# A change to a kernel

A Trainium2 kernel in raw Bass. Each change is traced through the code before it is run; then its result is given, and at the end why.

## The inputs

From the reference program:

~~~python
D_MODEL = 1024
BATCH = 1
SEQ = 256
DEPTH = 4
DEC_BATCH = 8
DEC_SEQ = 4
PAST_LEN = 2048
PAGE_SIZE = 128
N_MIXERS = 3
LAYER_MIXER = tuple(i % N_MIXERS for i in range(DEPTH))
N_GDN = LAYER_MIXER.count(0)
N_MLA = LAYER_MIXER.count(1)
N_MLSTM = LAYER_MIXER.count(2)
GDN_HEADS = D_MODEL // 128
GDN_DK = 128
GDN_DV = 128
GDN_CONV = 4
GDN_CHUNK = 64
GDN_QKV = GDN_HEADS * (2 * GDN_DK + GDN_DV)
GDN_Z = GDN_HEADS * GDN_DV
MLA_HEADS = D_MODEL // 128
MLA_NOPE = 128
MLA_ROPE = 64
MLA_V = 128
MLA_Q_RANK = 3 * D_MODEL // 8
MLA_KV_RANK = D_MODEL // 4
MLA_SCALE = (MLA_NOPE + MLA_ROPE) ** -0.5
ROPE_THETA = 10000.0
Q_BLOCK = 128
ML_HEADS = 4
ML_DK = D_MODEL // (2 * ML_HEADS)
ML_DV = D_MODEL // ML_HEADS
ML_CHUNK = 64
ML_QK = ML_HEADS * ML_DK
ML_V = ML_HEADS * ML_DV
D_FF = ((8 * D_MODEL // 3 + 127) // 128) * 128
EPS = 1e-6
kernel_name = 'hybrid_gdn_mla_mlstm_macaron_step'
~~~

The reference program's inputs, by name, type and shape:

~~~text
x_prompt: float32 [1, 256, 1024]
x_sample: float32 [8, 4, 1024]
state_gdn_S: float32 [2, 8, 8, 128, 128]
state_gdn_conv: float32 [2, 8, 3, 3072]
cache_mla_latent: float32 [1, 160, 128, 256]
cache_mla_rope: float32 [1, 160, 128, 64]
state_mlstm_C: float32 [1, 8, 4, 128, 256]
state_mlstm_n: float32 [1, 8, 4, 128]
state_mlstm_m: float32 [1, 8, 4]
page_table: int32 [8, 16]
norm_gains: float32 [4, 6, 1024]
w_ffn_up: float32 [4, 2, 1024, 5632]
w_ffn_down: float32 [4, 2, 2816, 1024]
gdn_w_in: float32 [2, 1024, 4112]
gdn_conv_w: float32 [2, 4, 3072]
gdn_a_log: float32 [2, 8]
gdn_dt_bias: float32 [2, 8]
gdn_norm_w: float32 [2, 128]
gdn_w_out: float32 [2, 1024, 1024]
mla_w_in: float32 [1, 1024, 704]
mla_q_norm: float32 [1, 384]
mla_kv_norm: float32 [1, 256]
mla_w_uq: float32 [1, 384, 1536]
mla_w_ukv: float32 [1, 256, 2048]
mla_w_out: float32 [1, 1024, 1024]
mlstm_w_in: float32 [1, 1024, 3080]
mlstm_i_bias: float32 [1, 4]
mlstm_f_bias: float32 [1, 4]
mlstm_w_out: float32 [1, 1024, 1024]
~~~

## The kernel

This version passes the check below. Parts that the changes do not touch are left out, as marked.

~~~python
from contextlib import ExitStack
import numpy as np
import concourse.bass as bass
from concourse import mybir
F32 = mybir.dt.float32
F32R = mybir.dt.float32r
I32 = mybir.dt.int32
ALU = mybir.AluOpType
ACT = mybir.ActivationFunctionType
AX = mybir.AxisListType
P = 128
D = 1024
KC = D // P
SEQ = 256
# ... lines 15 to 23 left out
CH = 64
# ... lines 25 to 33 left out
LV = 6
# ... lines 35 to 38 left out
def tables():
    def pack(items):
        cols, at, n = [], {}, 0
        for name, a in items:
# ... lines 43 to 46 left out
            cols.append(full)
        return np.concatenate(cols, axis=1), at
# ... lines 49 to 51 left out
    start_g = start_s | ((tok < SEQ) & (tok % CH == 0))
    start_m = start_s | (tok == 0)
    rows = lambda a: np.tile(a.astype(np.float32), (8, 1))
    ck, ci = np.arange(P)[:, None] % CH, np.arange(CH)[None, :]
# ... lines 56 to 59 left out
    gdn = [("mask", np.concatenate([add(ck <= ci), add(ck < ci)], axis=1)),
# ... lines 61 to 63 left out
           ("id2", (ck == ci).astype(np.float32)), ("sid", (st_k == st_i).astype(np.float32))]
    for l in range(1, LV):
# ... lines 66 to 75 left out
           ("eye", np.eye(LH, dtype=np.float32)), ("seq", np.tile(seqcol, (4, 1)))]
    half = ROPE // 2
    inv = (10000.0 ** (-np.arange(half, dtype=np.float32) / half)).astype(np.float32)
    pos = np.where(tok < SEQ, tok, PAST + (tok - SEQ) % NT).astype(np.float32)
    ang = (inv[:, None] * pos[None, :]).astype(np.float32)
    causal = np.where(i <= j, 0.0, NEG).astype(np.float32)
    own = np.full((NS, NB, NS), NEG, np.float32)
    for b in range(NB):
        for r in range(NS):
            own[r, b, b * NT:b * NT + r % NT + 1] = 0.0
    mla = [("cos", np.concatenate([np.cos(ang)] * 2)), ("sin", np.concatenate([-np.sin(ang), np.sin(ang)])),
           ("own", own.reshape(NS, NB * NS)), ("causal", np.concatenate([causal, 0 * causal, causal], axis=1)),
           ("fold", np.tile(np.eye(NS, dtype=np.float32), (4, 1))),
           ("norm", np.tile(np.array([[EPS * QR / D, EPS * KVR / D, EPS * EPS]], np.float32), (P, 1)))]
    base = [("ident", np.eye(P, dtype=np.float32)), ("turn", np.eye(P, CH, dtype=np.float32)), ("ones", np.ones((P, P), np.float32))]
    return {"c_base": pack(base), "c_gdn": pack(gdn), "c_mla": pack(mla), "c_mlstm": pack(mls)}
SIGNALS = {
# ... lines 93 to 103 stand in the diff
    "mla": dict(
        a_tab_in=32, a_pages_in=16, a_tok_out=96, a_lat_in0=512, a_lat_in1=512, a_lat_in2=512, a_lat_in3=512, a_wk_turned=4, a_css=2,
        a_k_done=4, a_v_done=4, a_ql_done=1, a_tok_turned=1, a_sc_done=8, a_p_turned=8,
        a_pv_done=8, a_own_done=1, a_lat_turned=80, a_ssc_done=8, a_sp_turned=8, a_spv_done=8, a_st_turned=1, a_c_turned=1,
        a_po_done=1, a_ol_done=1, a_ol_turned=1, a_so_done=1, a_so_turned=1, a_craw=3,
        a_csq=3, a_act_seq=2, a_croot=2, a_cq_hi=3, a_q_evac=4, a_v=4, a_ql=1, a_p=8, a_pt=8, a_o_hi=8,
        a_ev_a=40, a_ev_d=40, a_sp=8, a_spt=8, a_own_p=1, a_ce=1, a_wkt=4, a_cqn=3, a_ckv=1, a_cq_split=3, a_dve_seq=36,
        a_kr=1, a_q_cos=4, a_q=4, a_k=4, a_qz=1, a_qr2=1, a_olt=1, a_olf=2, a_s_hi=1,
        a_tok=1, a_pm=8, a_max=8, a_pn=8, a_o_low=8, a_o_split=1, a_own_m=1, a_own_s=1, a_smax=8,
        a_sol=8, a_cd=1, a_c=1, a_cb=2, a_po=1, a_so=1,
    ),
    "mlstm": dict(
        l_tab_in=80, l_c_in0=16, l_c_in1=16, l_c_in2=16, l_c_in3=16, l_c_out0=48, l_c_out1=64, l_rows_out=64,
        l_n_turned=2, l_col=1, l_sk=1, l_d=4, l_kk=4, l_ns=1, l_num=2, l_kt=2, l_cp=4, l_u=32, l_ot=5, l_zt=4,
        l_kq=4, l_v=4, l_o=6, l_o_normed=3, l_o_last=2, l_act_seq=1, l_lnp=1, l_lwi=1, l_colx=1, l_ws=1, l_w=4, l_hs=1, l_hn=8, l_cpe=4, l_sg=4,
        l_o_hi=6, l_n_out=1, l_c0_saved=16,
# ... lines 120 to 171 left out
def trunk(nc, a, subs):
# ... lines 173 to 187 left out
    def sem(name):
        name = place[here[0]][name][0] if name in place.get(here[0], {}) else name
        if name not in sems:
            sems[name] = ctx.enter_context(nc.semaphore(name))
        return sems[name]
    def before(name):
        return place[here[0]][name][1] if name in place.get(here[0], {}) else 0
    def once(eng, name, v):
        eng.wait_ge(sem(name), v + before(name))
    with ctx:
# ... lines 198 to 205 left out
        base = sb("base", [P, 2 * P + CH])
        ident, swapped, ones = base[:, 0:P], base[:, CH:CH + P], base[:, P + CH:2 * P + CH]
# ... lines 208 to 214 left out
        psum = ctx.enter_context(nc.psum_tensor("psum", [P, 8, 512], F32))
# ... lines 216 to 277 left out
        def act_split_half(act, u, part):
            half = slice(H * part, H * part + H)
# ... lines 280 to 291 left out
        def pe_unit(pe, u, outs, hi, lo, start, stop, i=0, ready=None, late=0, leave=None):
# ... lines 293 to 295 left out
            for m, out in enumerate(outs):
                if late and m == 1:
                    pe.wait_ge(ln_done, late)
                c = slice(m * P, min((m + 1) * P, n))
# ... lines 300 to 348 left out
        def pe_filled(pe, u, bank, count, cols=T):
            pe.wait_ge(hi_ready, u + 1)
            buf = w_hi[slot(u)]
            for _ in range(count):
                pe.matmul(psum[:, bank, 0:cols], buf[:, 0:P], buf[:, 256:256 + cols], start=True, stop=True)
# ... lines 354 to 387 left out
        first_half, last_half = slice(0, H), slice(H, KC)
# ... lines 389 to 508 left out
        def dve_update(dve, n):
            dve.wait_ge(r_ready, 2 * n + 2)
            t = sem("x_term")
            def chunk(i):
                w_ = KC // cuts(n + 1)
                c = slice(w_ * i, w_ * i + w_)
# ... lines 515 to 604 left out
        def dve_ffn(dve, n):
            u0, f0 = ubase[n], nffn[n] * PAIRS
            def pair(j, i, first=False, second=False):
# ... lines 608 to 623 left out
                sl = slice(2 * j, 2 * j + 2) if isinstance(i, int) else bass.ds(4 * i + 2 * j, 2)
# ... lines 625 to 641 left out
        SP, PE, ACTE, DVE, POOL = {"ffn": sp_ffn}, {"ffn": pe_ffn}, {"ffn": act_ffn}, {"ffn": dve_ffn}, {}
        token_tiles = [(slice(0, P), a["x_prompt"][0, 0:P, :], a["y_prompt"][0, 0:P, :]),
                       (slice(P, 2 * P), a["x_prompt"][0, P:2 * P, :], a["y_prompt"][0, P:2 * P, :]),
                       (slice(SEQ, T), a["x_sample"].rearrange("b t d -> (b t) d"),
# ... lines 646 to 653 left out
        if any(q[0] == "gdn" for q in subs):
# ... lines 655 to 664 left out
            ident_r, mask_r = carve_r("g_identr", [P, P]), carve_r("g_maskr", [P, 2 * CH])
# ... lines 666 to 675 left out
            M2 = [carve(f"g_m2{g}", [P, 4, 2, 2, CH]) for g in range(2)]
            B = [carve(f"g_b{g}", [P, 8, CH]) for g in range(2)]
            X = [carve(f"g_x{g}", [P, 8, CH]) for g in range(2)]
            XT = [carve(f"g_xt{g}", [P, 8, CH]) for g in range(2)]
# ... lines 680 to 693 left out
            R = [flat_f[:, 512 * g:512 * g + 512].rearrange("p (q i) -> p q i", q=8) for g in range(2)]
# ... lines 695 to 706 left out
            WT = nc.alloc_sbuf_tensor_at("g_wt", [P, 2, 2, 8, CH], F32, offset=free_at + 4 * karea)
            U = nc.alloc_sbuf_tensor_at("g_u", [P, 2, 2, 4, P], F32, offset=free_at + 4 * varea)
            KQM = [[nc.alloc_sbuf_tensor_at(f"g_kqm{g}{q}", [P, 4, NB, 2, NS], F32,
                                            offset=split_at + 4 * UNIT * (NSPL * (1 - g) + q)) for q in range(NSPL)] for g in range(2)]
            xspare = [nc.alloc_sbuf_tensor_at(f"g_xn{q}", [P, KC * T], F32, offset=xn_at + 4 * KC * T * q) for q in range(2)]
            flat2 = lambda v: v[:].rearrange("p k t -> p (k t)")
            slots = [flat2(y), flat2(sq), xspare[0][:], xspare[1][:]]
            S0 = [slots[h // 2][:, h % 2 * 1024:h % 2 * 1024 + 1024].rearrange("p (b e) -> p b e", b=NB) for h in range(HG)]
            KDs, RHS, Ys, Os = (v[:, 2048:2304].rearrange("p (g e) -> p g e", g=2) for v in slots)
            q4 = qkv[:].rearrange("p (a h) t -> p a h t", a=3)
        def gt(name):
            o, n, r = table["c_gdn"][name]
            return gtab[0:r, o:o + n]
        rows8 = lambda r: y[0:HG, r, :]
        smp = lambda v: v[..., SEQ:T]
        tile = lambda p: slice(p * P, (p + 1) * P)
# ... lines 723 to 729 stand in the diff
        quarter = lambda q: slice(q * NS, (q + 1) * NS)
        def sp_gdn(sp, n):
            gi, u0 = subs[n][2], ubase[n]
            for u in range(u0, u0 + NRAW):
                sp_unit(sp, u)
            once(sp, "unit_used", u0)
            sp.dma_start(gtab[:], a["c_gdn"]).then_inc(sem("g_tab_in"), 16)
            sp.dma_start(gsm[:, 0:1], a["gdn_dt_bias"][gi].rearrange("(h o) -> h o", o=1)).then_inc(sem("g_tab_in"), 16)
            sp.dma_start(gsm[:, 1:2], a["gdn_a_log"][gi].rearrange("(h o) -> h o", o=1)).then_inc(sem("g_tab_in"), 16)
            sp.dma_start(crow[:], a["state_gdn_conv"][gi].rearrange("b j c -> (b j) c")).then_inc(sem("g_conv_in"), 16)
            for u in range(u0 + NRAW, u0 + 17 + 2):
                sp_unit(sp, u)
                if u == u0 + 10:
                    state_in(sp, gi, (2, 3))
            once(sp, "g_trow_ready", 6)
            sp.dma_start(a["gdn_conv_p"][gi, 0], trow[0:3, :]).then_inc(sem("g_conv_out"), 16)
            sp.dma_start(a["gdn_conv_s"][gi].rearrange("b j c -> (b j) c"), trow[3:27, :]).then_inc(sem("g_conv_out"), 16)
            sp.wait_ge(unit_used, u0 + 17)
# ... lines 748 to 754 stand in the diff
            once(sp, "g_d", 2)
            once(sp, "g_s1", 1)
            once(sp, "g_t", 1)
            state_in(sp, gi, (0,))
            once(sp, "g_t", 2)
            state_in(sp, gi, (1,))
            once(sp, "g_s5", 2)
            for u in range(u0 + 19, u0 + 21):
                sp_unit(sp, u)
            once(sp, "g_conv_out", 32)
            for g in (1, 0):
                for hh in range(4):
                    h = 4 * g + hh
                    once(sp, ("g_s_new", "g_s_odd")[hh % 2], 4 * (1 - g) + 3 + hh // 2)
                    sp.dma_start(a["gdn_S_s"][gi, :, h].rearrange("b d e -> d b e"), S0[h]).then_inc(sem(f"g_s_out{g}"), 16)
            once(sp, "g_s", 8)
# ... lines 771 to 777 left out
        def pool_gdn(pool, n):
# ... lines 779 to 788 left out
            once(pool, "g_colc", 1)
# ... lines 790 to 796 left out
            for g in (1, 0):
                pool.tensor_tensor(Ym[:, g], Ys[:, g, None, :].to_broadcast([P, NB, P]),
                                   gt("seq")[:, :, None].to_broadcast([P, NB, P]), ALU.mult).then_inc(sem("g_ym"), 1)
            once(pool, "g_s0d", 8)
            def added(k):
                g, half, hh = 1 - k // 8, k // 4 % 2, k % 4
                once(pool, "g_ssu_copied", k // 2 + 1)
# ... lines 804 to 822 left out
        def pe_gdn(pe, n):
            gi, u0 = subs[n][2], ubase[n]
            pe_enter(pe, n, [(0, psum[:, m, 0:T], tile(m)) for m in range(2)] + [(1, psum[0:32 + HG, 4, 0:T], slice(0, 32 + HG))])
            once(pe, "g_conv_in", 16)
            for k in range(3 * HG):
                last = pe.transpose(psum[:, 6 + k // 12, (k % 12) * 24:(k % 12) * 24 + 24],
                                    crow[:, k * P:(k + 1) * P], ident[0:24, 0:24])
            last.then_inc(sem("g_hist_turned"), 1)
            for t in range(1, GDN_TURNS):
                if t >= 2:
                    once(pe, "g_evac", t - 1)
                b = 2 * (t % 2)
                pe_unit(pe, u0 + 1 + t, [psum[:, b, 0:T], psum[:, b + 1, 0:T]], xn(xn_hi), xn(xn_lo), True, True)
                if 6 <= t < 10:
                    squares_summed(pe, t - 6)
                elif t == 10:
                    gate_cols(pe)
            z_tile(pe, n, 4)
            decays(pe, 0)
            products(pe, 0)
            decays(pe, 1)
            z_tile(pe, n, 5)
# ... lines 845 to 853 stand in the diff
            inverse_x(pe, 1)
            sample_pairs(pe)
            inverse_z(pe, 2)
            sample_small(pe, 0)
            inverse_x(pe, 2)
            turned(pe, 0)
            sample_small(pe, 1)
            inverse_z(pe, 3)
            turned(pe, 1)
            inverse_x(pe, 3)
            turned(pe, 2)
            sample_small(pe, 2)
            inverse_z(pe, 4)
            turned(pe, 3)
            sample_old(pe, n, 1)
            inverse_x(pe, 4)
            turned(pe, 4)
# ... lines 871 to 882 left out
            for k in range(6):
                if k == 4:
                    once(pe, "g_ssu_copied", 8)
# ... lines 886 to 892 left out
            for g in range(2):
                once(pe, "g_o_split", 3 * g + 3)
                for m in range(2):
                    out, c = psum[:, m, 0:T], slice(m * P, (m + 1) * P)
# ... lines 897 to 902 left out
        def squares_summed(pe, j):
# ... lines 904 to 906 left out
            for h in (2 * j, 2 * j + 1):
                for a_ in range(2):
                    out = psum[96:96 + HG, 7, 0:T] if a_ else psum[64:64 + 2 * HG, 6, 0:T]
                    last = pe.matmul(out, gt("pickcol")[:, (15 - h if a_ else 7 - h):23 - h], SQ[:, a_, h, :],
# ... lines 911 to 913 left out
        def gate_cols(pe):
            once(pe, "g_rows", 2)
            once(pe, "g_egx", 1)
            once(pe, "g_gate_read", 2)
            once(pe, "g_ssr", 1)
            stacked, pick = y[0:STACK, GG, :], ident[0:STACK, :].rearrange("r (k a h) -> r k a h", k=4, a=4)
            for p in range(2):
                pe.matmul(psum[:, 4, 64 * p:64 * p + 32], stacked[:, tile(p)], pick[:, :, 0:2, 0:4], start=True, stop=True)
                for e in range(2):
                    pe.matmul(psum[halves(e), 4, 64 * p + 32:64 * p + 64], stacked[:, chunk(p, 1 - e)], pick[:, :, 0:2, 4:8],
# ... lines 924 to 944 left out
        def tails_turned(pe, r):
# ... lines 946 to 948 left out
            for q in (2 * r, 2 * r + 1):
                if q >= 2:
                    once(pe, "g_trow_ready", q - 1)
# ... lines 952 to 954 left out
        def decays(pe, g):
            if g == 0:
                once(pe, "g_tabr", 1)
                once(pe, "g_evac", GDN_TURNS)
            else:
                once(pe, "g_colc", 1)
            for k in range(2):
                bank = psum[:, DBANK[g][k], :]
                pe.matmul(bank.rearrange("q (n i) -> q n i", n=4), ident_r[:], mask_r[:, None, :].to_broadcast([P, 4, 2 * CH]),
                          start=True, stop=False)
                for hh in range(2):
                    h = 4 * g + 2 * k + hh
                    for e in range(2):
                        rows = y[0:HG, GG:GG + 2, 0:SEQ].rearrange("h a (p t) -> h p a t", p=2)[:, :, :, halves(e ^ g)]
                        out = bank[halves(e), hh * 256:hh * 256 + 256].rearrange("q (p a i) -> q p a i", p=2, a=2)
                        last = pe.matmul(out, gt("eye")[:, h:h + 1].to_broadcast([HG, CH]), rows, start=False, stop=hh == 1)
            last.then_inc(sem("g_d"), 1)
        def products(pe, g):
            if g == 0:
                once(pe, "g_silu", 8)
            else:
                once(pe, "g_m2", 1)
            for hh in range(4):
                for p in range(2):
                    for e in range(2):
                        out = psum[halves(e), KQBANK[hh // 2], hh % 2 * 256 + p * P:hh % 2 * 256 + p * P + P]
# ... lines 981 to 983 left out
        def turned(pe, t):
            g, p, v = t // 4, t // 2 % 2, t % 2
            if t == 0:
                once(pe, "g_s_kv", 1)
# ... lines 988 to 990 left out
            elif t < 6:
                once(pe, "g_tk", t // 2 + 1)
            for hh in range(4):
                if g == 0:
                    last = pe.transpose(psum[:, TBANK[t], hh * P:(hh + 1) * P], q4[:, 1 + v, hh, tile(p)], ident)
                else:
                    for e in range(2):
                        last = pe.matmul(psum[halves(e), TBANK[t], hh * P:(hh + 1) * P], q4[:, 1 + v, 4 + hh, chunk(p, 1 - e)],
                                         ident, start=True, stop=True)
            last.then_inc(sem("g_t"), 1)
        def sample_pairs(pe):
# ... lines 1002 to 1005 left out
            for g in range(2):
                for hh in range(4):
                    out = psum[quarter(hh), 0, g * 64:g * 64 + 64].rearrange("q (a i) -> q a i", a=2)
                    pe.matmul(out, gt("eye")[:, 4 * g + hh:4 * g + hh + 1].to_broadcast([HG, NS]), smp(y[0:HG, GG:GG + 2, :]),
                              start=False, stop=g == 1)
            for g in range(2):
                for hh in range(4):
                    out = psum[quarter(hh), 0, P + g * 64:P + g * 64 + 64].rearrange("q (a i) -> q a i", a=2)
                    last = pe.matmul(out, smp(q4[:, 1, 4 * g + hh, :]), smp(q4[:, 0:2, 4 * g + hh, :]), start=True, stop=True)
            last.then_inc(sem("g_s1"), 1)
            for v in range(2):
                for g in range(2):
                    for hh in range(4):
                        c = 256 * v + g * P
                        last = pe.matmul(psum[quarter(hh), 1, c:c + P], smp(q4[:, 1 + v, 4 * g + hh, :]), ident,
                                         start=True, stop=True)
            last.then_inc(sem("g_s1"), 1)
# ... lines 1023 to 1033 stand in the diff
            for g in range(2):
# ... lines 1035 to 1058 stand in the diff
                for hh in range(4):
                    c = P * 2 + 64 * k + g * NS
                    lhsT = (XTs, Bs, Rs)[k]
                    rhs = (gt("sid")[quarter(hh), :], Xs[quarter(hh), g, :], XTs[quarter(hh), g, :])[k]
                    last = pe.matmul(psum[quarter(hh), 0, c:c + NS], lhsT[quarter(hh), g, :], rhs, start=True, stop=True)
            last.then_inc(sem(f"g_s{2 + k}"), 1)
        def sample_old(pe, n, g):
            once(pe, "g_kqm", 2 - g)
            once(pe, "g_s_xt2", 1)
            once(pe, f"g_s_in{g}", 64)
            for t in range(2):
                for b in range(NB):
                    for hh in range(4):
                        c = 256 * t + g * P
                        last = pe.matmul(psum[quarter(hh), 0, c:c + P], KQM[g][slot(ubase[n] + 16)][:, hh, b, t, :], S0[4 * g + hh][:, b, :],
                                         start=b == 0, stop=b == NB - 1)
            last.then_inc(sem("g_s5"), 1)
        def sample_solved(pe):
            once(pe, "g_s_rhs", 1)
            once(pe, "g_tv", 3)
            for g in range(2):
                for hh in range(4):
                    last = pe.matmul(psum[quarter(hh), 1, g * P:(g + 1) * P], XTs[quarter(hh), g, :], RHS[quarter(hh), g, :],
                                     start=True, stop=True)
            last.then_inc(sem("g_s6"), 1)
        def sample_output(pe):
            once(pe, "g_s_y", 1)
            for g in range(2):
                for hh in range(4):
                    last = pe.matmul(psum[quarter(hh), 1, 256 + g * P:256 + (g + 1) * P], M2s[quarter(hh), g, 0, :],
# ... lines 1089 to 1095 stand in the diff
                for hh in range(4):
                    for e in range(2):
                        last = pe.matmul(psum[halves(e), UBANK[g][p], hh * P:(hh + 1) * P],
                                         XT[g][halves(e), 2 * hh + p, :], Vb[halves(e), g, p, hh, :], start=True, stop=True)
                last.then_inc(sem("g_u"), 1)
            if g == 1:
                once(pe, "g_ue", 1)
            for hh in range(4):
                for p in range(2):
                    for e in range(2):
                        q = 2 * hh + p
                        last = pe.matmul(psum[:, WBANK[g][e], q * CH:(q + 1) * CH], Kb[halves(e), g, p, hh, :],
                                         XT[g][halves(e), q, :], start=True, stop=True)
                        if q == 7:
                            last.then_inc(sem("g_w"), 1)
        def sample_update(pe, ks):
            for k in ks:
# ... lines 1113 to 1116 left out
                else:
                    once(pe, ("g_s_new", "g_ssu_copied")[k % 2], k // 2)
                pe.matmul(psum[:, k % 2, :].rearrange("q (b e) -> q b e", b=4), KDs[quarter(hh), g, :],
                          Ym[quarter(hh), g, 4 * half:4 * half + 4, :], start=True, stop=True).then_inc(sem("g_ssu"), 1)
        def chain(pe, c):
# ... lines 1122 to 1125 left out
            else:
                once(pe, "g_s", 2 * c)
                for hh in range(4):
                    for g in range(2):
                        last = pe.matmul(psum[halves(e ^ g), SUBANK[g], hh * P:(hh + 1) * P], WT[:, g, e, 2 * hh + p, :],
                                         S[:, 4 * g + hh, :], start=True, stop=True)
                        if hh == 3:
                            last.then_inc(sem("g_ws"), 1)
                if c == 2:
                    once(pe, "g_qe", 2)
                for hh in range(4):
                    for g in range(2):
                        last = pe.matmul(psum[halves(e ^ g), QSBANK[g], hh * P:(hh + 1) * P], q4[:, 0, 4 * g + hh, chunk(p, e)],
                                         S[:, 4 * g + hh, :], start=True, stop=True)
                        if e == 1 and hh == 3:
                            last.then_inc(sem("g_qs"), 1)
                sample_update(pe, range(4 * c, 4 * c + 2))
                once(pe, "g_y", 2 * c)
            for hh in range(4):
                for g in range(2):
                    last = pe.matmul(psum[:, SUBANK[g], hh * P:(hh + 1) * P], KD[halves(e ^ g), g, p, hh, :],
                                     U[halves(e ^ g), g, p, hh, :], start=True, stop=True)
                    if hh == 3:
                        last.then_inc(sem("g_su"), 1)
            if c == 2:
                once(pe, "g_o", 2)
                once(pe, "g_ay_copied", 2)
            for hh in range(4):
                for g in range(2):
                    last = pe.matmul(psum[halves(e ^ g), AYBANK[g], hh * P:(hh + 1) * P], M2[g][halves(e ^ g), hh, p, 0, :],
                                     U[halves(e ^ g), g, p, hh, :], start=True, stop=True)
                    if e == 1 and hh == 3:
                        last.then_inc(sem("g_ay"), 1)
# ... lines 1159 to 1161 left out
        def outputs_turned(pe, k):
# ... lines 1163 to 1173 left out
            last.then_inc(sem("g_ot"), 1)
        def act_gdn(act, n):
# ... lines 1176 to 1209 left out
            def decay(g):
                once(act, "g_d", g + 1)
                for hh in range(4):
                    for p in range(2):
                        c = 8 * p + 4 * g + hh
                        last = act.activation(M2[g][:, hh, p].rearrange("q a i -> q (a i)"),
                                              psum[:, DBANK[g][hh // 2], hh % 2 * 256 + p * P:hh % 2 * 256 + p * P + P],
                                              ACT.Exp, bias=BIAS[:, c:c + 1])
                last.then_inc(sem("g_dt"), 1)
            def tail_rows(q):
                once(act, "g_tail_turned", q + 1)
                act.activation(trow[:, 512 * q:512 * q + 512], psum[0:27, 2 + q % 2, :], ACT.Copy
                               ).then_inc(sem("g_trow_ready"), 1)
            def x_copy(l, g):
                once(act, "g_x_done", 2 * l + g + 1)
                act.activation(X[g][:].rearrange("q n i -> q (n i)"), psum[:, XBANK[g], :], ACT.Copy).then_inc(sem("g_x"), 1)
# ... lines 1226 to 1228 left out
                for hh in range(4):
                    c = 8 * p + 4 * g + hh
                    last = act.activation(Vb[:, g, p, hh, :], psum[:, TBANK[t], hh * P:(hh + 1) * P], ACT.Copy,
                                          scale=CE[:, 0, c:c + 1])
                last.then_inc(sem("g_tv"), 1)
            def z_silu(j):
                if j < 2:
                    once(act, "g_evac", GDN_TURNS)
                else:
                    once(act, "g_z_in", 2 * j - 2)
                act.activation(gz[:, 2 * j:2 * j + 2, :], gz[:, 2 * j:2 * j + 2, :], ACT.Silu).then_inc(sem("g_zs"), 1)
            act.preload_act_table_set("natural_log_exp_and_others")
            once(act, "g_colc", 1)
            act.activation(LK[:], KINDS[:, 6, :], ACT.Ln, bias=eps_t[:, 0:1]).then_inc(sem("g_lk"), 1)
            once(act, "g_e", 1)
            act.activation(CE[:], CE[:], ACT.Exp).then_inc(sem("g_ce"), 1)
# ... lines 1245 to 1255 stand in the diff
            once(act, "g_s1", 1)
            for g in range(2):
                last = act.activation(M2s[:, g].rearrange("q a i -> q (a i)"), psum[:, 0, 64 * g:64 * g + 64], ACT.Exp,
                                      bias=BIAS[:, 16 + g:17 + g])
            last.then_inc(sem("g_dts"), 1)
            once(act, "g_s2", 1)
            act.activation(Xs[:].rearrange("q g i -> q (g i)"), psum[:, 0, 256:320], ACT.Copy).then_inc(sem("g_s_x"), 1)
            x_copy(2, 0)
            x_copy(2, 1)
            act.preload_act_table_set("silu_and_others")
            z_silu(0)
            z_silu(1)
            once(act, "g_conv_out", 32)
            once(act, "g_ce", 1)
            v_scaled(1)
            x_copy(3, 0)
# ... lines 1272 to 1282 left out
            for g in range(2):
                if g == 1:
                    once(act, "g_s6", 1)
                    act.activation(Ys, psum[:, 1, 0:256].rearrange("q (g e) -> q g e", g=2), ACT.Copy).then_inc(sem("g_s_y"), 1)
                for p in range(2):
                    once(act, "g_u", 2 * g + p + 1)
# ... lines 1289 to 1302 left out
            def hi(k):
# ... lines 1304 to 1307 left out
                cols = slice(SEQ, T) if p is None else tile(p)
                act.activation(xn_hi[:, 4 * g:4 * g + 4, cols], FT[k], ACT.Copy
                               ).then_inc(sem("g_o_hi"), 1)
            def update_copied(k):
                once(act, "g_ssu", k + 1)
                if k > 4:
                    once(act, "g_s_odd", k // 2 - 1)
                act.activation(SSU[k // 2 % 2], psum[:, 1, :], ACT.Copy).then_inc(sem("g_ssu_copied"), 1)
            def q_scaled(p):
                for g in range(2):
                    once(act, "g_qs", 2 * p + g + 1)
                    for hh in range(4):
                        c = 8 * p + 4 * g + hh
                        rows = slice(0, P) if p else halves(1 - g)
# ... lines 1322 to 1324 left out
            def squared(p, g, heads=range(4), whole=True):
                once(act, "g_o", 2 * p + g + 1)
                if p == 0:
                    once(act, "g_ay_copied", g + 1)
# ... lines 1329 to 1337 left out
            once(act, "g_su", 2)
# ... lines 1339 to 1344 left out
            root(0, slice(16, 18))
# ... lines 1346 to 1350 left out
            for g in range(2):
                once(act, "g_ay", g + 1)
                act.activation(O[halves(g), g, 0].rearrange("q h e -> q (h e)"), psum[halves(g), AYBANK[g], :], ACT.Copy
                               ).then_inc(sem("g_ay_copied"), 1)
# ... lines 1355 to 1359 left out
            root(1, slice(0, 8))
# ... lines 1361 to 1365 left out
            root(2, slice(8, 16))
# ... lines 1367 to 1401 left out
        def dve_gdn(dve, n):
# ... lines 1403 to 1444 left out
            dve.tensor_copy(mask_r[:], gt("mask"))
            dve.tensor_copy(smask_r[:], gt("smask")).then_inc(sem("g_tabr"), 1)
# ... lines 1447 to 1464 left out
            for t in range(1, GDN_TURNS):
                i, was = GDN_ORDER[t], GDN_ORDER[t - 1]
                if t == 10:
                    once(dve, "g_ss", 2)
                    step(dve.tensor_copy(y[64:64 + 2 * HG, GG, :], psum[64:64 + 2 * HG, 6, 0:T]))
                    dve.tensor_copy(y[96:96 + HG, GG, :], psum[96:96 + HG, 7, 0:T]).then_inc(sem("g_ssr"), 1)
# ... lines 1471 to 1477 left out
                elif t == 3:
                    once(dve, "g_egl", 1)
                    dve.tensor_tensor(gsm[:, 16:112].rearrange("h (c k) -> h c k", c=12),
                                      gsm[:, 4:16, None].to_broadcast([HG, 12, HG]),
                                      gt("eye")[:, None, :].to_broadcast([HG, 12, HG]), ALU.mult).then_inc(sem("g_egx"), 1)
# ... lines 1483 to 1488 left out
            dve.tensor_copy(COLS[:, 144:240], psum[:, 4, 144:240]).then_inc(sem("g_colc"), 1)
# ... lines 1490 to 1493 left out
            def decayed(g):
                once(dve, "g_dt", g + 1)
                once(dve, "g_kq", g + 1)
                for k in range(2):
                    m2 = M2[g][:, 2 * k:2 * k + 2].rearrange("q h p a i -> q (h p a i)")
                    last = dve.tensor_tensor(m2, psum[:, KQBANK[k], :], m2, ALU.mult)
                last.then_inc(sem("g_m2"), 1)
                once(dve, "g_m2", g + 1)
                step(dve.tensor_tensor(B[g][:], gt("id2")[:, None, :].to_broadcast([P, 8, CH]),
                                       M2[g][:, :, :, 1, :].rearrange("q h p i -> q (h p) i"), ALU.subtract))
                dve.tensor_tensor(XT[g][:], B[g][:], gt("first")[:, None, :].to_broadcast([P, 8, CH]), ALU.mult
                                  ).then_inc(sem("g_xt"), 1)
            def z_evacuated(t):
                if t % 2 == 0:
                    once(dve, "g_zt", t // 2 - 1)
                else:
                    dve.wait_ge(unit_used, u0 + 14 + t // 2)
                dve.tensor_tensor(gz[:, t, :], psum[:, t % 2, 0:T], rr[:, 0, :], ALU.mult).then_inc(sem("g_z_in"), 1)
            def masked_z(l):
                for g in range(2):
                    once(dve, "g_z_done", 2 * (l - 1) + g + 1)
                    dve.tensor_tensor(R[g], psum[:, ZBANK[g], :].rearrange("q (n i) -> q n i", n=8),
# ... lines 1516 to 1522 stand in the diff
                once(dve, "g_t", t + 1)
                cols = slice(8 * p + 4 * g, 8 * p + 4 * g + 4)
                for k, dst in ((1, Kb), (2, KD)):
                    last = dve.tensor_tensor(dst[:, g, p], four(psum[:, TBANK[t], :]),
                                             CE[:, k, cols, None].to_broadcast([P, 4, P]), ALU.mult)
                last.then_inc(sem("g_tk"), 1)
            once(dve, "g_colc", 1)
            once(dve, "g_lk", 1)
            stt(out=BIAS[:], in0=gg, scalar=-1.0, in1=LK[:], op0=ALU.mult, op1=ALU.subtract)
            stt(out=CE[:, 0], in0=LK[:], scalar=0.5, in1=lnb, op0=ALU.mult, op1=ALU.add)
            dve.tensor_copy(CE[:, 3], gg)
            dve.tensor_tensor(CE[:, 2], ed, LK[:], ALU.subtract)
            dve.tensor_tensor(CE[:, 1], lnb, gg, ALU.add).then_inc(sem("g_e"), 1)
            dve.tensor_scalar(QE[:], ssq, EPS * P, EPS * EPS * P, ALU.mult, ALU.add)
            z_evacuated(4)
            decayed(0)
            z_evacuated(5)
# ... lines 1540 to 1545 stand in the diff
            once(dve, "g_s1", 1)
            once(dve, "g_dts", 1)
            m2s = M2s[:].rearrange("q g a i -> q (g a i)")
            step(dve.tensor_tensor(m2s, psum[:, 0, P:2 * P], m2s, ALU.mult))
            step(dve.tensor_tensor(Bs[:], gt("sid")[:, None, :].to_broadcast([P, 2, NS]), M2s[:, :, 1, :], ALU.subtract))
            dve.tensor_tensor(XTs[:], Bs[:], gt("sfirst")[:, None, :].to_broadcast([P, 2, NS]), ALU.mult).then_inc(sem("g_s_xt"), 1)
            masked_z(2)
            once(dve, "g_s1", 2)
            once(dve, "g_ce", 1)
            dve.tensor_tensor(KDs, two(psum[:, 1, 0:256]), sc(2), ALU.mult)
            dve.tensor_tensor(RHS, two(psum[:, 1, 256:512]), sc(0), ALU.mult).then_inc(sem("g_s_kv"), 1)
            xt_copy(2)
            once(dve, "g_s3", 1)
            dve.tensor_tensor(Rs[:], psum[:, 0, 320:384].rearrange("q (g i) -> q g i", g=2),
                              gt("slevel")[:, None, :].to_broadcast([P, 2, NS]), ALU.mult).then_inc(sem("g_s_r"), 1)
            once(dve, "g_conv_out", 32)
            k_scaled(0)
            masked_z(3)
            xt_copy(3)
            k_scaled(2)
            masked_z(4)
            xt_copy(4)
# ... lines 1568 to 1570 left out
            xt_copy(5)
# ... lines 1572 to 1574 left out
            once(dve, "g_s_kv", 1)
            dve.tensor_tensor(RHS, RHS, Ys, ALU.subtract).then_inc(sem("g_s_rhs"), 1)
            for g in range(2):
                for e in range(2):
                    once(dve, "g_w", 2 * g + e + 1)
                    dve.tensor_copy(WT[:, g, e ^ g].rearrange("q n i -> q (n i)"), psum[:, WBANK[g][e], :]).then_inc(sem("g_we"), 1)
            once(dve, "g_s7", 1)
            dve.tensor_tensor(Os, Os, two(psum[:, 1, 256:512]), ALU.add).then_inc(sem("g_s_o"), 1)
            def updated(k):
                g, half, hh = 1 - k // 8, k // 4 % 2, k % 4
                once(dve, "g_ssu", k + 1)
# ... lines 1586 to 1592 left out
            def gated(k):
                p, g = (None, None, 0, 0, 1, 1)[k], k % 2
                once(dve, "g_ot", k + 1)
                src = psum[:, OBANK[k], 0:P] if p is None else psum[:, OBANK[k], :]
                cols = slice(SEQ, T) if p is None else tile(p)
                stt(out=FT[k], in0=four(src), scalar=vec[:, V_GN + gi:V_GN + gi + 1], in1=gz[:, 4 * g:4 * g + 4, cols],
                    op0=ALU.mult, op1=ALU.mult).then_inc(sem("g_f"), 1)
            def low(k):
                p, g = (None, None, 0, 0, 1, 1)[k], k % 2
                once(dve, "g_o_hi", OUT_ORDER.index(k) + 1)
                cols = slice(SEQ, T) if p is None else tile(p)
                dve.tensor_tensor(xn_lo[:, 4 * g:4 * g + 4, cols], FT[k],
                                  xn_hi[:, 4 * g:4 * g + 4, cols].bitcast(F32), ALU.subtract).then_inc(sem("g_o_split"), 1)
            def state_added(c, g):
                once(dve, "g_su", 2 * c + g + 1)
# ... lines 1608 to 1614 left out
            for c in range(4):
                p, e = c // 2, c % 2
                if c > 0:
                    for g in range(2):
                        once(dve, "g_ws", 2 * (c - 1) + g + 1)
                        yv = U[halves(e ^ g), g, p]
                        dve.tensor_tensor(yv, yv, four(psum[halves(e ^ g), SUBANK[g], :]), ALU.subtract).then_inc(sem("g_y"), 1)
# ... lines 1622 to 1624 left out
                if c == 0:
                    updated(0)
                    mean(0, slice(16, 18))
                if e == 1:
                    for g in range(2):
                        once(dve, "g_ay", 2 * p + g + 1)
                        once(dve, "g_qe", 2 * p + g + 1)
                        rows = slice(0, P) if p else halves(1 - g)
                        dve.tensor_tensor(O[rows, g, p], O[rows, g, p], four(psum[rows, AYBANK[g], :]), ALU.add
                                          ).then_inc(sem("g_o"), 1)
                if c == 2:
                    mean(1, slice(0, 8))
# ... lines 1637 to 1641 left out
            mean(2, slice(8, 16))
# ... lines 1643 to 1664 left out
        def gates(dve, step):
# ... lines 1666 to 1672 left out
            step(dve.tensor_tensor_scan(rows8(GG), gt("keep"), rows8(AB), 0.0, ALU.mult, ALU.add))
            g64 = rows8(GG)[:, 0:SEQ].rearrange("h (c i) -> h c i", i=CH)
            g4 = smp(rows8(GG)).rearrange("h (b t) -> h b t", b=NB)
            dve.tensor_copy(gsm[:, 4:8, None], g64[:, :, CH - 1:CH])
            dve.tensor_copy(gsm[:, 8:16, None], g4[:, :, NT - 1:NT]).then_inc(sem("g_gl"), 1)
            dve.tensor_tensor(rows8(GB), rows8(GG), rows8(LNB), ALU.add).then_inc(sem("g_rows"), 1)
        def gate_ends(dve):
            ends = y[64:64 + HG, GG, :]
            g64 = rows8(GG)[:, 0:SEQ].rearrange("h (c i) -> h c i", i=CH)
            g4 = smp(rows8(GG)).rearrange("h (b t) -> h b t", b=NB)
            dve.tensor_tensor(ends[:, 0:SEQ].rearrange("h (c i) -> h c i", i=CH),
                              g64[:, :, CH - 1:CH].to_broadcast([HG, 4, CH]), g64, ALU.subtract)
            dve.tensor_tensor(smp(ends).rearrange("h (b t) -> h b t", b=NB),
                              g4[:, :, NT - 1:NT].to_broadcast([HG, NB, NT]), g4, ALU.subtract).then_inc(sem("g_rows"), 1)
# ... lines 1687 to 1695 left out
        if any(q[0] == "mlstm" for q in subs):
# ... lines 1697 to 1722 left out
            LFT = [lf[:, 512 * k:512 * k + 512].rearrange("p (h i) -> p h i", h=4) for k in range(4)]
            LFS = [lf[:, 2048 + P * g:2048 + P * g + P].rearrange("p (h i) -> p h i", h=4) for g in range(2)]
# ... lines 1725 to 1791 left out
        def pe_mlstm(pe, n):
            u0 = ubase[n]
            pe_enter(pe, n, [(0, psum[:, m, 0:T], tile(m)) for m in range(2)] + [(1, psum[0:32 + LH, 4, 0:T], slice(0, 32 + LH))])
            once(pe, "l_tab_in", 80)
            pe.transpose(psum[:, 6, 0:NB * LH], nrow[:], ident[0:NB * LH, 0:NB * LH]).then_inc(sem("l_n_turned"), 1)
            for i in range(1, 8):
# ... lines 1798 to 1805 left out
                else:
                    pe.wait_ge(lo_ready, u + 1)
                    wh, wl = wview(w_hi[slot(u)], u), wview(w_lo[slot(u)], u)
                    for t, (cols, _, _) in enumerate(token_tiles):
                        out = psum[0:cols.stop - cols.start, b + t // 2, (t % 2) * LC:(t % 2 + 1) * LC]
                        for k in range(KC):
                            pe.matmul(out, xn_hi[:, k, cols], wh[:, k, :], start=k == 0, stop=False)
                            pe.matmul(out, xn_hi[:, k, cols], wl[:, k, :], start=False, stop=False)
                            last = pe.matmul(out, xn_lo[:, k, cols], wh[:, k, :], start=False, stop=k == KC - 1)
# ... lines 1815 to 1850 left out
            for g in range(2):
                if g == 1:
                    once(pe, "l_o_split", 6)
                for m in range(2):
                    if g == 0 and m == 1:
                        once(pe, "l_o_last", 2)
                    out, c = psum[:, m, 0:T], slice(m * P, (m + 1) * P)
# ... lines 1858 to 1995 left out
        def act_mlstm(act, n):
# ... lines 1997 to 2072 left out
            def high(k):
                it, g = l_item(k)
                once(act, "l_f", k + 1)
                src, cols = (LFS[g], slice(SEQ, T)) if it is None else (LFT[2 * it + g], tile(it))
                act.activation(xn_hi[:, 4 * g:4 * g + 4, cols], src, ACT.Copy).then_inc(sem("l_o_hi"), 1)
# ... lines 2078 to 2093 left out
        def dve_mlstm(dve, n):
# ... lines 2095 to 2232 left out
            def low(k):
                it, g = l_item(k)
                once(dve, "l_o_hi", k + 1)
                src, cols = (LFS[g], slice(SEQ, T)) if it is None else (LFT[2 * it + g], tile(it))
                dve.tensor_tensor(xn_lo[:, 4 * g:4 * g + 4, cols], src, xn_hi[:, 4 * g:4 * g + 4, cols].bitcast(F32),
# ... lines 2238 to 2379 left out
        def pe_mla(pe, n):
# ... lines 2381 to 2385 left out
            for out, c in ((psum[:, 7, 0:T], slice(0, P)), (psum[0:ROPE, 6, 0:T], slice(P, P + ROPE))):
# ... lines 2387 to 2412 left out
            for i in range(4):
# ... lines 2414 to 2421 left out
                for j, (c0, m) in enumerate(((0, P), (P, ROPE), (192, P), (192 + P, ROPE))):
# ... lines 2423 to 2427 left out
                    for k in range(3):
                        if i == 0 and j == 0:
                            once(pe, "a_cq_split", k + 1)
                        c = slice(c0, c0 + m)
# ... lines 2432 to 2459 left out
            for t, (cols, _, _) in enumerate(token_tiles):
                m = cols.stop - cols.start
                for k in range(2):
                    pe.transpose(psum[0:m, 6 + k, t * P:(t + 1) * P], ckvT[:, k, cols], ident)
            once(pe, "a_kr", 1)
            once(pe, "a_v", 1)
            for t, (cols, _, _) in enumerate(token_tiles):
                last = pe.transpose(psum[0:cols.stop - cols.start, 0, t * ROPE:(t + 1) * ROPE], krT[:, cols],
# ... lines 2468 to 2499 left out
        def head_scores(pe, h):
            if h > 0:
                once(pe, "a_pm", h)
            for i in range(2):
                out = psum[:, 5, i * P:i * P + (i + 1) * P]
                qs = slice(i * P, (i + 1) * P)
# ... lines 2506 to 2515 left out
        def head_attend(pe, h):
            once(pe, "a_pt", h + 1)
            out, vh = psum[:, 3, :], slice(h * P, (h + 1) * P)
# ... lines 2519 to 2577 left out
        def samples_folded(pe):
# ... lines 2579 to 2588 left out
            for e in range(2):
                half = slice(e * KVR, (e + 1) * KVR)
# ... lines 2591 to 2724 left out
        def dve_mla(dve, n):
# ... lines 2726 to 2772 left out
            for k in range(2):
                rs = slice(k * P, (k + 1) * P)
# ... lines 2775 to 2878 left out
        def pe_load(pe):
# ... lines 2880 to 2885 left out
            for t, (cols, _, _) in enumerate(token_tiles):
                m = cols.stop - cols.start
# ... lines 2888 to 2900 left out
        def load_half(eng, copy, t, h):
            cols = token_tiles[t][0]
            eng.wait_ge(x_turned, 2 * t + h + 1)
            copy(x[:, H * h:H * h + H, cols], psum[:, 2 * t + h, :].rearrange("p (k t) -> p k t", k=H)).then_inc(x_loaded, 1)
# ... lines 2905 to 2909 left out
        def pe_rows(pe):
            def turn(src, bank, t, h, done):
                cols = token_tiles[t][0]
                for q in range(H):
                    last = pe.transpose(psum[0:cols.stop - cols.start, bank, q * P:(q + 1) * P], src[:, H * h + q, cols], ident)
                last.then_inc(done, 1)
            def sums(src, first, last):
                for t, (cols, _, _) in enumerate(token_tiles):
                    ins = pe.matmul(psum[0:cols.stop - cols.start, 5, t:t + 1], src[:, cols], ones[:, 0:1],
# ... lines 2919 to 2938 left out
        def _(sp):
            sp.dma_start(base[:], a["c_base"]).then_inc(sem("base_in"), 16)
            for t, (cols, src, _) in enumerate(token_tiles):
                sp.dma_start(xin(t)[0:cols.stop - cols.start], src).then_inc(sem(f"x_in{t}"), 16)
# ... lines 2943 to 2949 left out
            for t, (cols, _, dst) in enumerate(token_tiles):
                for h in range(2):
                    part = slice(512 * h, 512 * h + 512)
                    sp.wait_ge(row_done, 2 * t + h + 1)
                    sp.dma_start(dst[:, part], rows[0:cols.stop - cols.start, t, part]).then_inc(sem("y_stored"), 16)
# ... lines 2955 to 3061 left out
~~~

## The check

Each version is built for the chip and then run in the instruction-level simulator with its race detector on. The run must end, and the outputs must be finite and agree with the reference within bounds. A version can fail by a data race, a semaphore race, a deadlock, NaN or inf, wrong values, a read of memory that it has not written, or a refusal by the build. The simulator fills memory that was never written with NaN and refuses most reads of bytes that still belong to an earlier tile. The race detector takes semaphore waits and drains, with what follows from them, as order. Queue order serves between TensorE's matmuls and transposes, except in the row-tile case below; on another engine it does not order a compute instruction's write after an earlier compute instruction's read, whatever the distance. It also counts as data races, when nothing orders them, two engines on one PSUM bank and 32-partition quadrant, reads included; two matmuls from different row tiles of one tiling mode into one bank and quadrant; and two Pool instructions in which different Q7 cores both read or both write the same 16 partitions, the cores being counted from each operand's start partition. A wait on an engine's compute instruction covers its earlier compute instructions. Most reads of SBUF or PSUM bytes last written under another tensor's name are refused, padding included.

## Change 1, to the kernel above

~~~diff
--- before.py
+++ after.py
@@ -93,11 +93,11 @@
     "gdn": dict(
         g_tab_in=48, g_conv_in=16, g_conv_out=32, g_s_in0=64, g_s_in1=64, g_s_out0=64, g_s_out1=64, g_sp_out=16,
         g_hist_turned=1, g_tail_turned=6, g_ss=2, g_cols=1, g_zt=2, g_zs=4, g_d=2, g_kq=2, g_t=8, g_s1=2, g_s2=1, g_s3=1, g_s4=1, g_s5=2,
-        g_s6=1, g_s7=1, g_x_done=10, g_z_done=10, g_xt_done=10, g_u=4, g_w=4, g_ws=6, g_qs=4, g_su=8, g_ay=4, g_ot=6, g_ssu=16, g_ssu_copied=8, g_ay_copied=2,
+        g_s6=1, g_s7=1, g_x_done=10, g_z_done=10, g_xt_done=12, g_u=4, g_w=4, g_ws=6, g_qs=4, g_su=8, g_ay=4, g_ot=6, g_ssu=16, g_ssu_copied=8, g_ay_copied=2,
         g_evac=14, g_silu=12, g_sq=8, g_act_seq=4, g_lnp=1, g_alog=1, g_egl=1, g_lk=1, g_ce=1, g_trow_ready=6, g_dt=2,
         g_dts=1, g_tv=4, g_x=10, g_s_x=1, g_s_xt2=1, g_s_y=1, g_ue=4, g_qe=4, g_ms=5, g_ro=3, g_on=3, g_on_d=1, g_on_p=2, g_o_hi=6,
         g_dve_seq=12, g_hist_in=10, g_tap=12, g_tapped=24, g_z_in=4, g_hist=1, g_cbuf_half=2, g_cbuf_set=1, g_conv=12, g_tail=12, g_gate_read=2, g_abs=1, g_gl=1,
-        g_rows=2, g_egx=1, g_ssr=1, g_colc=1, g_tabr=1, g_e=1, g_m2=2, g_xt=12, g_tk=4, g_s_xt=1, g_s_kv=1, g_s_r=1, g_s_rhs=1,
+        g_rows=2, g_egx=1, g_ssr=1, g_colc=1, g_tabr=1, g_e=1, g_m2=2, g_xt=14, g_tk=4, g_s_xt=1, g_s_kv=1, g_s_r=1, g_s_rhs=1,
         g_s_o=1, g_r=10, g_we=4, g_y=6, g_s=8, g_o=4, g_mq=3, g_f=6, g_o_split=6, g_s_new=8, g_s_odd=8,
         g_zero=2, g_kqm=2, g_s0d=8, g_ym=2, g_se=6,
     ),
@@ -723,7 +723,7 @@
         chunk = lambda p, e: slice(p * P + e * CH, p * P + e * CH + CH)
         LNB, GG, GB, SP_, AB = 0, 1, 2, 4, 6
         STACK, OUT_ORDER = 96 + HG, (2, 4, 0, 3, 5, 1)
-        DBANK, KQBANK, ZBANK, XBANK, XTBANK = ((2, 3), (4, 5)), (6, 7), (2, 6), (4, 5), (3, 7)
+        DBANK, KQBANK, ZBANK, XBANK, XTBANK = ((2, 3), (4, 5)), (6, 7), (2, 6), (4, 5), (7, 3)
         TBANK, UBANK, WBANK = (1, 1, 1, 1, 1, 1, 4, 5), ((2, 4), (3, 7)), ((5, 6), (0, 2))
         SUBANK, QSBANK, AYBANK, OBANK = (4, 5), (2, 6), (3, 7), (2, 6, 4, 5, 3, 7)
         halves = lambda e: slice(e * CH, (e + 1) * CH)
@@ -748,7 +748,7 @@
             state_in(sp, gi, (4,))
             once(sp, "g_x_done", 3)
             state_in(sp, gi, (5,))
-            once(sp, "g_xt_done", 2)
+            once(sp, "g_xt_done", 4)
             state_in(sp, gi, (6,))
             once(sp, "g_z_done", 4)
             state_in(sp, gi, (7,))
@@ -845,9 +845,9 @@
             tails_turned(pe, 0)
             products(pe, 1)
             tails_turned(pe, 1)
-            inverse_first(pe, 0)
             z_tile(pe, n, 6)
             tails_turned(pe, 2)
+            inverse_first(pe, 0)
             inverse_first(pe, 1)
             inverse_z(pe, 1)
             z_tile(pe, n, 7)
@@ -1023,11 +1023,17 @@
         def inverse_first(pe, g):
             once(pe, "g_xt", g + 1)
             once(pe, "g_dt", 2)
+            once(pe, ("g_m2", "g_trow_ready")[g], (2, 6)[g])
             for q in range(8):
+                cols = slice(q * CH, (q + 1) * CH)
                 for e in range(2):
-                    last = pe.matmul(psum[halves(e), XBANK[g], q * CH:(q + 1) * CH], XT[g][halves(e), q, :],
-                                     gt("id2")[halves(e), :], start=True, stop=True)
-            last.then_inc(sem("g_x_done"), 1)
+                    turned_ = pe.matmul(psum[halves(e), XBANK[g], cols], XT[g][halves(e), q, :], gt("id2")[halves(e), :],
+                                        start=True, stop=True)
+                for e in range(2):
+                    moved = pe.matmul(psum[halves(1 - e), XTBANK[g], cols], gt("id2")[halves(e), :], XT[g][halves(e), q, :],
+                                      start=True, stop=True)
+            turned_.then_inc(sem("g_x_done"), 1)
+            moved.then_inc(sem("g_xt_done"), 1)
         def inverse_z(pe, l):
             if l == 1:
                 once(pe, "g_trow_ready", 6)
@@ -1035,24 +1041,26 @@
                 once(pe, "g_x", 2 * (l - 1) + g + 1)
                 for q in range(8):
                     for e in range(2):
-                        last = pe.matmul(psum[halves(e), ZBANK[g], q * CH:(q + 1) * CH], B[g][halves(e), q, :],
+                        last = pe.matmul(psum[halves(1 - e), ZBANK[g], q * CH:(q + 1) * CH], B[g][halves(e), q, :],
                                          X[g][halves(e), q, :], start=True, stop=True)
                 last.then_inc(sem("g_z_done"), 1)
         def inverse_x(pe, l):
             for g in range(2):
-                once(pe, "g_xt", 2 * (l - 1) + g + 1)
+                once(pe, "g_xt", 2 * l + g + 1)
                 once(pe, "g_r", 2 * (l - 1) + g + 1)
+                for q in range(8):
+                    cols = slice(q * CH, (q + 1) * CH)
+                    for e in range(2):
+                        there = halves(1 - e)
+                        if l < LV - 1:
+                            made = pe.matmul(psum[halves(e), XBANK[g], cols], XT[g][there, q, :], R[g][there, q, :],
+                                             start=True, stop=True)
+                        home = halves(e) if l == LV - 1 else there
+                        made_t = pe.matmul(psum[home, XTBANK[g], cols], R[g][there, q, :], XT[g][there, q, :],
+                                           start=True, stop=True)
                 if l < LV - 1:
-                    for q in range(8):
-                        for e in range(2):
-                            last = pe.matmul(psum[halves(e), XBANK[g], q * CH:(q + 1) * CH], XT[g][halves(e), q, :],
-                                             R[g][halves(e), q, :], start=True, stop=True)
-                    last.then_inc(sem("g_x_done"), 1)
-                for q in range(8):
-                    for e in range(2):
-                        last = pe.matmul(psum[halves(e), XTBANK[g], q * CH:(q + 1) * CH], R[g][halves(e), q, :],
-                                         XT[g][halves(e), q, :], start=True, stop=True)
-                last.then_inc(sem("g_xt_done"), 1)
+                    made.then_inc(sem("g_x_done"), 1)
+                made_t.then_inc(sem("g_xt_done"), 1)
         def sample_small(pe, k):
             once(pe, ("g_s_xt", "g_s_x", "g_s_r")[k], 1)
             for g in range(2):
@@ -1089,7 +1097,7 @@
                                      Ys[quarter(hh), g, :], start=True, stop=True)
             last.then_inc(sem("g_s7"), 1)
         def solved(pe, g):
-            once(pe, "g_xt", 2 * (LV - 1) + g + 1)
+            once(pe, "g_xt", 2 * LV + g + 1)
             once(pe, "g_tv", 4)
             once(pe, "g_tk", 4)
             for p in range(2):
@@ -1245,11 +1253,9 @@
             decay(0)
             decay(1)
             act_split(act, u0 + 17)
-            for q in range(4):
+            for q in range(6):
                 tail_rows(q)
             x_copy(0, 0)
-            tail_rows(4)
-            tail_rows(5)
             x_copy(0, 1)
             x_copy(1, 0)
             x_copy(1, 1)
@@ -1516,7 +1522,7 @@
                                       gt(f"level{l}")[:, None, :].to_broadcast([P, 8, CH]), ALU.mult).then_inc(sem("g_r"), 1)
             def xt_copy(l):
                 for g in range(2):
-                    once(dve, "g_xt_done", 2 * (l - 1) + g + 1)
+                    once(dve, "g_xt_done", 2 * l + g + 1)
                     dve.tensor_copy(XT[g][:].rearrange("q n i -> q (n i)"), psum[:, XTBANK[g], :]).then_inc(sem("g_xt"), 1)
             def k_scaled(t):
                 g, p = t // 4, t // 2 % 2
@@ -1540,6 +1546,7 @@
             decayed(1)
             dve_split(dve, u0 + 17)
             z_evacuated(6)
+            xt_copy(0)
             masked_z(1)
             z_evacuated(7)
             xt_copy(1)
~~~

### Trace

1. The hunks in order.
 - `SIGNALS`: `g_xt_done` 10 to 12, `g_xt` 12 to 14.
 - `XTBANK`: (3, 7) to (7, 3).
 - `sp_gdn`: wait on `g_xt_done` 2 to 4.
 - `pe_gdn`: `inverse_first(0)` moves behind `z_tile(6)` and `tails_turned(2)`.
 - `inverse_first`: a wait on `g_m2` 2 or `g_trow_ready` 6, and a copy of XT into the other half of `XTBANK[g]`.
 - `inverse_z`: output to `halves(1 - e)`.
 - `inverse_x`: operands from `there`, X and XT products interleaved, a `home` choice, waits raised by 2.
 - `solved`: wait on `g_xt` `2 * LV + g + 1`.
 - `act_gdn`: six `tail_rows` before `x_copy(0, 0)`.
 - `xt_copy`: index `2 * l + g + 1`; a new `xt_copy(0)` before `masked_z(1)`.

2. Counts. `decayed(0)` and `decayed(1)` raise `g_xt` to 2, and `xt_copy(0..5)` adds 12, giving 14. `g_xt_done` gets two from `inverse_first` and ten from `inverse_x(1..5)`, giving 12. `g_x_done` gets 2 + 8 = 10, since `made` is signalled only for l < 5. All three agree with the table, so the `before` offsets of a later gdn pass agree too. The packing of signals in `place` is left out.

3. Indices of the waits. `xt_copy(0)` waits for 1 and 2, which are the `moved` increments. `inverse_x(1)` waits for `g_xt` 3 and 4, the two copies of `xt_copy(0)`. At l=3 it waits for 7 and 8, from `xt_copy(2)`. At l=5 it waits for 11 and 12, from `xt_copy(4)`. `solved` waits for 13 and 14, from `xt_copy(5)`. SP's value 4 is the second signal of level 1, the same event that 2 named before.

4. Do the halves still hold the right data? Take e=0. `inverse_first` writes X into half 0 and `id2.T @ XT` = XT into half 1 of `XTBANK`; `xt_copy(0)` places it in half 1 of `XT[g]`. `inverse_z(1)` contracts B and X over half 0 and writes half 1, so R for this block is in half 1. `inverse_x(1)` has `there` = half 1: X' = XT.T R goes to half 0, and XT' = R.T XT stays in half 1. A middle trip, l=3, repeats that. At l=5 `home = halves(e)`, half 0, so `xt_copy(5)` returns XT to half 0, where `solved` reads `XT[g][halves(e), ...]`. The e=1 block mirrors it. The tables use `ck` modulo CH in the printed `id2`, so it is alike in both halves. The construction of `level{l}` is left out; the printed `ck` is likewise periodic. The algebra is unchanged.

5. Are the new matmuls legal? Row half e with column half 1 - e is a 64 by 64 tile at an aligned position. The Trainium skill says row and column tiling compose, with row set by the operands' start partition and column by the output's. lhsT and rhs share a half in every new call. Each output is 64 fp32 columns inside one bank.

6. Do two row tiles meet in one bank and quadrant? Within `inverse_first`, `XBANK` half e comes only from row half e, and `XTBANK` half 1 - e only from row half e. Within `inverse_z` and `inverse_x` each half of each bank also has one source half. Across levels the source does change: `XBANK` half 0 is fed by row half 0 at level 0 and by row half 1 at level 1. The order runs `g_x_done`, `x_copy(0, g)`, `g_x`, which `inverse_z(1)` awaits before `inverse_x(1)`. For `XTBANK`, level 0 feeds half 1 from row half 0, level 1 from row half 1; `xt_copy(0)` and `g_xt` 3 or 4 lie between. From level 4 to level 5 `g_xt` 11 or 12 lies between. These are semaphore chains, not queue order.

7. First use of the banks. For g=0 the banks are 4 and 7. Bank 4 was read by `decay(1)`; `g_dt` 2 covers it. Bank 7 was read by `decayed(1)` as `KQBANK[1]`; the new `g_m2` 2 covers it. For g=1 the banks are 5 and 3. Bank 5 is covered by `g_dt` 2. Bank 3 holds odd `tail_rows`; `g_trow_ready` 6 covers all of them. While `tail_rows(5)` reads bank 3, g=0 is writing only 4 and 7. Bank 6, first written by `inverse_z(1)` for g=1, is covered by `g_m2` 2, and bank 2 by `g_trow_ready` 6.

8. Handover to later users. `solved(0)` writes `UBANK[0]` = (2, 4) and `WBANK[0]` = (5, 6). Banks 2 and 6 were last read by `masked_z(5)`, whose `g_r` 9 and 10 were awaited in `inverse_x(5)`. Banks 4 and 5 are covered by `g_tk` 4 and `g_tv` 4 for the turned tiles. `solved(1)` writes 3 and 7 after `g_xt` 14, which follows both final XT copies, so the bank swap makes no hole.

9. Does an SBUF overwrite overtake a reader? `xt_copy(0)` overwrites `XT[g]` that both products of `inverse_first` read. `moved` at q=7, e=1 is the last matmul, and the TensorE completes matmuls in program order by the skill's TensorE page, so its signal covers `turned_` too. In `inverse_x`, `made` fires one matmul before the end; `x_copy` then writes X, which the trailing `made_t` does not read, and reads `XBANK`, which it does not write. `masked_z(l + 1)` rewrites R only after `g_z_done` of the next level, later than `made_t`. The DVE's write of XT in `decayed` and its rewrite are joined through PE's `g_xt` wait and the `g_xt_done` signal.

10. Is there a cycle? PE reaches `tails_turned(2)`, whose q=4 and q=5 need `g_trow_ready` 3 and 4. ACT supplies them from `tail_rows(2)` and `(3)`, fed by `tails_turned(1)`. `z_tile(6)` needs the split of unit u0+17; `act_split` precedes `tail_rows`, and `dve_split` follows only `decayed(1)`, whose products PE issued earlier. DVE then does `z_evacuated(6)` and blocks on `xt_copy(0)`; PE's `inverse_first(0)` and `(1)` need only `g_m2` 2, `g_xt` 2 and `g_trow_ready` 6, none behind that block. `inverse_z(1)` needs ACT's `x_copy(0, g)`, then `masked_z(1)` runs. `z_tile(7)` precedes `z_evacuated(7)`; `xt_copy(1)` needs `inverse_x(1)`, which needs `g_r` already given. No cycle shows. The body of `z_tile` is left out.

11. SP's `state_in` gates. `state_in` 4 and 5 write over `xn` storage after `unit_used` u0+17, the value `z_evacuated(7)` also takes as the end of the z tiles. The moved calls leave that wait in place.

12. The riskiest new access is the first level's XT copy into bank 7 and its change of row tile at level 1. `g_m2` 2 closes the former, `xt_copy(0)` with `g_xt` 3 the latter. No fault follows from the printed lines; what remains is in the left-out bodies of `z_tile`, the level tables and `place`. The forecast is a pass.

Verdict before the run: it passes the check (chance of passing: 88 in 100).

### Result

The version passed the check. It also gave the right result on a Trainium2 chip.

## Why change 1 passed

A near version failed with a data race:

~~~text
PsumBankConflict: PSUM bank conflict (core 0): PE WRITE(psum) and the earlier DVE READ(psum) both use PSUM bank 7, partitions 64-95, and nothing orders them: the earlier instruction is DVE instruction #296 and engine PE is only synchronized with DVE instructions through #293.
Prior Instruction I-22956 : DVE TensorTensor out=[dt.float32@g_m21_76_set+512:[[1024, 128], [1, 512]]] in=[dt.float32@psum_set+3584:[[4096, 128], [1, 512]], dt.float32@g_m21_76_set+512:[[1024, 128], [1, 512]]] op=AluOpType.mult  update:S[mix73]++1
[cut]
~~~

From that version to this one:

~~~diff
--- before.py
+++ after.py
@@ -1024,6 +1024,5 @@
             once(pe, "g_xt", g + 1)
             once(pe, "g_dt", 2)
-            if g == 1:
-                once(pe, "g_trow_ready", 6)
+            once(pe, ("g_m2", "g_trow_ready")[g], (2, 6)[g])
             for q in range(8):
                 cols = slice(q * CH, (q + 1) * CH)
~~~

The weakest place is the first write of `inverse_first(0)` into its new bank. `XTBANK` is now (7, 3), so `moved` at e=0 writes `halves(1)`, partitions 64-127, of bank 7. That bank is also `KQBANK[1]`, which `decayed(1)` reads at k=1, the instruction that raises `g_m2` to 2.

`once(pe, "g_xt", g + 1)` gives g=0 only value 1, from `decayed(0)`. `g_dt` 2 orders ACT, not DVE, and the earlier wait in `products(pe, 1)` is `g_m2` 1. Only `once(pe, ("g_m2", "g_trow_ready")[g], (2, 6)[g])` orders PE behind the read.

The near version lacked that wait at g=0. Its message names a PE write against a DVE read of bank 7, partitions 64-95. DVE #296 multiplies `psum_set+3584`, which is 7 times 512, into `g_m21` and increments a semaphore: the k=1 multiply of `decayed(1)`. PE was synchronized only through #293, likely the `g_xt` increment of `decayed(0)`. The PE instruction is not named; it is likely the first `moved`.

The deciding rule is in the message and in the Trainium skill's PSUM page: two engines on one bank and 32-partition quadrant must be ordered, or the chip raises a collision when their accesses overlap in time. At g=1, bank 3 is guarded by `g_trow_ready` 6, which both versions wait for. The near version on a chip: not run.

The trace in hindsight. The forecast was right. Step 7 decided it: bank 7 "was read by `decayed(1)` as `KQBANK[1]`; the new `g_m2` 2 covers it", and step 12 named the same access as the riskiest. The near run confirms that this wait carries the order. Step 10 has two slips, neither of which changes its conclusion. It says that `z_tile(6)` needs the split of unit u0+17, but `z_evacuated(7)` takes the end of the z tiles as `unit_used` u0+17, and that count is reached when unit u0+16 is used, so tiles 6 and 7 belong to unit u0+16. It also says that `inverse_first` needs only three signals, but it waits for `g_dt` 2 as well, which ACT gives without waiting for the blocked `xt_copy(0)`. Steps 2, 4 and 10 rested partly on left-out lines (`place`, the level tables, `z_tile`), and said so. Step 8 also leaned on calls not printed, `masked_z(5)` and the late `turned` tiles, without saying so. The pass settles those doubts for this check: no cycle, no wrong value and no semaphore fault arose from them. The chip result settles the values there.

To carry over. When a matmul is given a PSUM bank it did not use at that point before, find the last read of that bank by each other engine and check that the waits ahead of the matmul reach that very instruction, since a wait for an earlier group's result does not.
